# A change to a kernel

A Trainium2 kernel in Tile. Each change is traced through the code before it is run; then its result is given, and at the end why.

## The reference

~~~python
import numpy as np
def setup_inputs():
    batch, heads, seq, dim = 8, 12, 512, 64
    depth = int(np.log2(seq))
    return {
        "Q": np.random.randn(batch, heads, seq, dim).astype(np.float32),
        "K": np.random.randn(batch, heads, seq, dim).astype(np.float32),
        "V": np.random.randn(batch, heads, seq, dim).astype(np.float32),
    }
def reference(Q: np.ndarray, K: np.ndarray, V: np.ndarray) -> np.ndarray:
    batch, heads, seq, dim = Q.shape
    scale = 1.0 / np.sqrt(dim)
    mask = np.zeros((seq, seq))
    for i in range(seq):
        mask[i, i] = 1
        parent = i
        while parent > 0:
            parent = (parent - 1) // 2
            mask[i, parent] = 1
    scores = np.einsum('bhqd,bhkd->bhqk', Q, K) * scale
    scores = scores + (1 - mask) * (-1e9)
    weights = np.exp(scores - np.max(scores, axis=-1, keepdims=True))
    weights = weights / (np.sum(weights, axis=-1, keepdims=True) + 1e-10)
    return np.einsum('bhqk,bhkd->bhqd', weights, V).astype(np.float32)
import numpy as _np_drawn
_drawn = setup_inputs
def setup_inputs():
    _np_drawn.random.seed(105976188)
    return _drawn()
~~~

## The kernel

This version passes the check below.

~~~python
from contextlib import ExitStack
import numpy as np
import ml_dtypes
import concourse.bass as bass
import concourse.tile as tile
from concourse import bass_utils, mybir
from concourse._compat import with_exitstack
CODE = 2048.0
CODE_ROWS = 40
CODE_BITS = 16
NOUT = 10
BEHIND = 64
LANES = 8
COARSE = range(1, 12)
COARSE_K = range(1, 12)
BESIDE = {"K": range(3, 12), "Q": range(3, 12)}
K_BY_POOL = range(6, 12)
UNITS = (
    ("A", 0), ("B", 0), ("L", 3), ("L", 1), ("A", 3), ("B", 3),
    ("T", 0), ("T", 3), ("T", 2), ("T", 1),
    ("A", 2), ("B", 2), ("L", 0), ("L", 2), ("A", 1), ("B", 1),
)
ROWS = {"T": 0, "L": 32, "A": 64, "B": 96}
TOP = 6
TILE2 = (0, 12, 10, 2)
SELF = (2, 3, 2, 3)
ORDER = (2, 0, 3, 1)
PLACE = (1, 3, 0, 2)
def _psum_unit(u):
    return 9 * (u % 2) + u // 2
def _slot_layout(t):
    found = sorted((_psum_unit(u), ROWS[kind]) for u, (kind, s) in enumerate(UNITS) if s == t)
    return [r for _, r in found], [u for u, _ in found]
def _runs_layout(t):
    found = sorted(
        (u % 8 + 9 * (u < 8), ROWS[kind] // 32) for u, (kind, s) in enumerate(UNITS) if s == t
    )
    units, kinds = [p for p, _ in found], [k for _, k in found]
    for first in range(8):
        for x in range(-3, 4):
            for y in range(-3, 4):
                blocks = [first, first + y, first + x, first + x + y]
                if min(blocks) >= 0 and max(blocks) < 8 and [b % 4 for b in blocks] == kinds:
                    return units, (first, x, y)
    raise AssertionError(kinds)
def _nodes(u0):
    return np.concatenate(
        [4 * (ROWS[kind] + np.arange(32)) + t for kind, t in UNITS[u0:u0 + 4]]
    )
def _path(n):
    return [1.0 if c == "1" else -1.0 for c in bin(n + 1)[3:]]
def _mask_codes():
    k1 = np.zeros((64, 128), np.float32)
    q1 = np.zeros((64, 4, 128), np.float32)
    k2 = np.zeros((64, 128), np.float32)
    q2 = np.zeros((64, 4, 128), np.float32)
    for c, node in enumerate(_nodes(TOP)):
        path = _path(node)
        assert len(path) <= 7
        k1[:len(path), c] = np.array(path) * CODE
        k1[7, c] = -len(path) * CODE
    def bits(place):
        return np.array([1.0 if place >> n & 1 else -1.0 for n in range(5)])
    for c in range(128):
        block, place = divmod(c, 32)
        row = 5 * (block // 2)
        k2[row:row + 5, c] = bits(place) * CODE
        k2[10 + block, c] = CODE
    for t in range(4):
        for p in range(128):
            node = 4 * p + t
            path = _path(node)[:7]
            q1[:len(path), PLACE[t], p] = path
            q1[7, PLACE[t], p] = 1.0
            if p < 32:
                continue
            up = [node]
            while up[-1] > 0:
                up.append((up[-1] - 1) // 2)
            q2[10:14, PLACE[t], p] = -7.0
            tile_nodes = _nodes(TILE2[SELF[t] if p < 64 else t])
            found = [divmod(c, 32) for c in range(128) if tile_nodes[c] in up]
            assert len({block // 2 for block, _ in found}) == len(found)
            for block, place in found:
                row = 5 * (block // 2)
                q2[row:row + 5, PLACE[t], p] = bits(place)
                q2[10 + block, PLACE[t], p] = -5.0
    return np.concatenate([k1, q1.reshape(64, -1), k2, q2.reshape(64, -1)], axis=1)
EYE = ((0, 1, 2), (2, 3, 2), (6, -2, -1), (0, 3, 2), (1, 2, 1))
def _eye_twice():
    return np.concatenate([np.eye(128, dtype=np.float32)] * 2, axis=1)
@with_exitstack
def kernel_body(
    ctx: ExitStack,
    tc: tile.TileContext,
    Q: bass.AP,
    K: bass.AP,
    V: bass.AP,
    out: bass.AP,
):
    nc = tc.nc
    B, H, S, D = Q.shape
    P = nc.NUM_PARTITIONS
    assert S == 512 and D == 64 and P == 128 and (B * H) % 4 == 0
    scale = float(1.0 / np.sqrt(D))
    NH = B * H
    NQ = NH // 4
    NP = 2 * NQ
    KB, VB = 8, 16
    GP = KB // 2
    assert NH % VB == 0
    fp32 = mybir.dt.float32
    bf16 = mybir.dt.bfloat16
    AF = mybir.ActivationFunctionType
    ALU = mybir.AluOpType
    Qr = Q.rearrange("b h (p t) d -> p (b h) (t d)", t=4)
    Kr = K.rearrange("b h (p t) d -> p (b h) (t d)", t=4)
    Vr = V.rearrange("b h (p t) d -> p (b h) (t d)", t=4)
    Qc = Q.rearrange("b h (p s) d -> (b h p) (s d)", s=16)
    Kc = K.rearrange("b h (p s) d -> (b h p) (s d)", s=16)
    Or = out.rearrange("b h (p t) d -> p (b h) (t d)", t=4)
    perm_dram = nc.inline_tensor(_eye_twice().astype(ml_dtypes.bfloat16), name="tree_eye")
    code_dram = nc.inline_tensor(
        _mask_codes()[0:CODE_BITS].astype(ml_dtypes.bfloat16), name="tree_codes"
    )
    ctx.enter_context(tc.manual_schedule())
    consts = ctx.enter_context(tc.tile_pool(name="consts", bufs=1))
    loads = ctx.enter_context(tc.tile_pool(name="loads", bufs=3))
    beside = ctx.enter_context(tc.tile_pool(name="beside", bufs=2))
    vloads = ctx.enter_context(tc.tile_pool(name="vloads", bufs=3))
    work = ctx.enter_context(tc.tile_pool(name="work", bufs=2))
    etpool = ctx.enter_context(tc.tile_pool(name="etpool", bufs=3))
    small = ctx.enter_context(tc.tile_pool(name="small", bufs=4))
    opool = ctx.enter_context(tc.tile_pool(name="opool", bufs=NOUT))
    olast = ctx.enter_context(tc.tile_pool(name="olast", bufs=GP))
    psS = ctx.enter_context(tc.tile_pool(name="psS", bufs=1, space=bass.MemoryType.PSUM))
    psT = ctx.enter_context(tc.tile_pool(name="psT", bufs=1, space=bass.MemoryType.PSUM))
    psO = ctx.enter_context(tc.tile_pool(name="psO", bufs=1, space=bass.MemoryType.PSUM))
    ptile = consts.tile([P, 256], bf16)
    codes = consts.tile([P, 1280], bf16)
    qcoarse = consts.tile([P, 2, 4, 4, 32], bf16)
    mixed = consts.tile([P, 2, 4, 8, 4], bf16)
    first = {}
    for name, src in (("K", Kr), ("Q", Qr)):
        first[name] = olast.tile([P, 2, 4, D], fp32, name="ol")
    def first_load(eng, name, src):
        eng.dma_start(
            out=first[name][:, :, :, :].rearrange("p h t d -> p h (t d)"), in_=src[:, 0:2, :]
        )
    first_load(nc.sync, "K", Kr)
    nc.scalar.dma_start(out=ptile[:, :], in_=perm_dram.ap())
    first_load(nc.scalar, "Q", Qr)
    nc.vector.memset(codes[0:64, :], 0.0)
    nc.sync.dma_start(out=codes[0:CODE_BITS, :], in_=code_dram.ap())
    eye = ptile[:, 0:256]
    def eye_blocks(first, x, y, eye=eye):
        return bass.AP(
            eye.tensor, eye.offset + 32 * first,
            [list(eye.ap[0]), [32 * x, 2], [32 * y, 2], [1, 32]],
        )
    runs = [
        (units, eye_blocks(*blocks, mixed[:, :, :, :, :].rearrange("p n k r h -> p (n k r h)")))
        for units, blocks in map(_runs_layout, range(4))
    ]
    qperm, *perms = [eye_blocks(*e) for e in EYE]
    k1code = codes[:, 0:128]
    q1code = codes[:, 128:640]
    k2code = codes[:, 640:768]
    q2code = codes[:, 768:1280]
    idle = consts.tile([P, 512], bf16)
    nc.vector.memset(idle[:, :], 0.0)
    warm = small.tile([P, 1], fp32, name="warm")
    nc.vector.memset(warm[:, :], 0.0)
    nc.scalar.activation(out=warm[:, :], in_=warm[:, :], func=AF.Exp, scale=scale)
    nc.scalar.copy(out=codes[64:64 + CODE_ROWS, :], in_=codes[0:CODE_ROWS, :])
    NV = 2
    NE = 3
    vts, e2s = [], []
    for n in range(NE):
        e2_n = consts.tile([P, 2, 4, 128], bf16, name=f"e2_{n}")
        nc.vector.memset(e2_n[:, :, :, 0:32], 0.0)
        e2s.append(e2_n)
    for n in range(NV):
        vt_n = consts.tile([P, VB, 5, D + 2], bf16, name=f"vt{n}")
        nc.vector.memset(vt_n[:, :, :, D:D + 1], 1.0)
        vts.append(vt_n)
    def head(i, a):
        g, x = divmod(i, GP)
        return KB * g + GP * a + x if g in COARSE else 2 * i + a
    def eye_order():
        for n in range(2):
            src = eye[:, 0:128].rearrange("p (h k r) -> p k r h", h=4, k=4)
            nc.gpsimd.tensor_copy(out=mixed[:, n, :, :, :], in_=src)
    def code_order(rows):
        for n, code in enumerate((q1code, q2code)):
            src = code[rows:rows + CODE_ROWS, :].rearrange("r (t p x) -> r x t p", t=4, x=4)
            nc.gpsimd.tensor_copy(out=qcoarse[rows:rows + CODE_ROWS, n, :, :, :], in_=src)
    qsts, ksts, vsts = {}, {}, {}
    issued = {(name, h) for name in ("kst", "qst") for h in (0, 1)}
    qTs, kTs, kqps, obs, ets, ofs = {}, {}, {}, {}, {}, {}
    def load(kept, pool, name, size, src, h0, n):
        b = h0 // size
        issued.update((name, h) for h in range(h0, h0 + n))
        if b not in kept:
            kept[b] = pool.tile([P, size, 4, D], bf16, name=name)
        return nc.gpsimd.dma_start(
            out=kept[b][:, h0 % size:h0 % size + n, :, :].rearrange("p h t d -> p h (t d)"),
            in_=src[:, h0:h0 + n, :],
        )
    def load_coarse(kept, name, src, h0, n):
        assert n == KB
        issued.update((name, h) for h in range(h0, h0 + n))
        to = kept[h0 // KB] = loads.tile([P, 2, 16, D], bf16, name=name)
        return nc.gpsimd.dma_start(
            out=to[:, :, :, :].rearrange("p g s d -> p g (s d)"),
            in_=src[32 * h0:32 * (h0 + n), :].rearrange("(g r) c -> r g c", g=2),
        )
    def load_k(h0, n):
        if h0 // KB in COARSE_K:
            return load_coarse(ksts, "kst", Kc, h0, n)
        return load(ksts, loads, "kst", KB, Kr, h0, n)
    def load_q(h0, n):
        if h0 // KB in COARSE:
            return load_coarse(qsts, "qst", Qc, h0, n)
        return load(qsts, loads, "qst", KB, Qr, h0, n)
    def load_v(h0, n):
        return load(vsts, vloads, "vst", VB, Vr, h0, n)
    def spread(copy, o, part, h0, h1):
        vt, vst = vts[o % NV][:, :, :, :], vsts[o][:, :, :, :]
        assert all(("vst", VB * o + h) in issued for h in range(h0, h1))
        vt, vst = vt.bitcast(mybir.dt.uint32), vst.bitcast(mybir.dt.uint32)
        w = D // 2
        if part < 4:
            first, slot, step = ((2, 0, 3), (2, 2, -1), (1, 3, -3), (1, 1, 1))[part]
            src = vst[32:64, h0:h1, slot, :]
            src = bass.AP(
                src.tensor, src.offset, [list(src.ap[0]), list(src.ap[1]), [step * w, 2], [1, w]]
            )
            dst = vt[32 * part:32 * part + 32, h0:h1, first:first + 3:2, 0:w]
        elif part < 6:
            r = part - 4
            src = vst[64:128, h0:h1, r:3 + r:2, :]
            dst = vt[64 * r:64 * r + 64, h0:h1, 1 + r:4 + r:2, 0:w]
        else:
            j = part - 6
            src = vst[0:32, h0:h1, UNITS[TOP + j][1], :]
            dst = vt[32 * j:32 * j + 32, h0:h1, 0, 0:w]
        return copy(out=dst, in_=src)
    def spread_top(o, h0=0, h1=VB):
        for part in range(6, 10):
            spread(nc.gpsimd.tensor_copy, o, part, h0, h1)
        for part in ((), (4, 5), (4, 5), (4, 5, 2))[min(o, 3)]:
            spread(nc.gpsimd.tensor_copy, o, part, h0, h1)
    besides = {}
    def lay_beside(copy, name, g):
        kept = (ksts if name == "K" else qsts)[g]
        to = besides[name, g] = beside.tile([P, GP, 4, 2, D], bf16, name=f"{name}beside")
        dst = to[:, :, :, :, :].bitcast(mybir.dt.uint32)
        src = kept[:, :, :, :].bitcast(mybir.dt.uint32)
        if g not in COARSE:
            src = src.rearrange("p (x a) t w -> p x t a w", a=2)
        elif name == "Q" or g in COARSE_K:
            src = src.rearrange("p a s w -> p s a w")
        else:
            src = src.rearrange("p (a x) t w -> p (x t) a w", a=2)
        if g in COARSE:
            dst = dst.rearrange("p x t a w -> p (x t) a w")
        copy(out=dst, in_=src)
    def lay_q(g):
        lay_beside(nc.gpsimd.tensor_copy, "Q", g)
    def lay_early(g):
        lay_beside(nc.gpsimd.tensor_copy, "K", g)
    halves_of, every = [slice(64 * a, 64 * a + 64) for a in range(2)], slice(0, P)
    def turned(name, g, t, both, single):
        if g in BESIDE[name]:
            return [(every, both(besides[name, g]).rearrange("p a d -> p (a d)"))]
        return [(halves_of[a], single(a)) for a in range(2)]
    def transpose_one(dst, rows, units, src, perm):
        step = units[1] - units[0]
        if units[2] - units[1] == step:
            dst = dst[rows, units[0]:units[3] + 1:step, :]
        else:
            gap = units[2] - units[0]
            dst = dst[rows, units[0]:units[0] + 2 * gap, :].rearrange(
                "p (x y) c -> p x y c", x=2
            )[:, :, 0:2, :]
        nc.tensor.transpose(out=dst, in_=src, identity=perm)
    def transpose_keys(i, kqp, half):
        g, x = divmod(i, GP)
        assert all(("kst", head(i, a)) in issued for a in range(2))
        for t in range(4):
            for rows, src in turned(
                "K", g, t, lambda b: b[:, x, t, :, :], lambda a: ksts[g][:, head(i, a) % KB, t, :]
            ):
                transpose_one(kqp[:, half, :, :], rows, _slot_layout(t)[1], src, perms[t])
    def transpose_rows(i, x):
        g = i // GP
        for half in range(2):
            j = 2 * x + half
            for t, (units, perm) in enumerate(runs):
                for rows, src in turned(
                    "K", g, t, lambda b: b[:, j, t, :, :], lambda a: ksts[g][:, a, 4 * j + t, :]
                ):
                    dst = kqps[i][rows, half, units[0], :]
                    dst = bass.AP(
                        dst.tensor, dst.offset,
                        [list(dst.ap[0])] + [[32 * (u - units[0]), 2] for u in units[2:0:-1]] + [[1, 32]],
                    )
                    nc.tensor.transpose(out=dst, in_=src, identity=perm)
    def transpose_coarse(i):
        g, x = divmod(i, GP)
        kqps[i] = kqps[i - 1] if x == 3 else psT.tile([P, 2, 32, 32], bf16, name="kqp")
        if x < 2 and g in COARSE_K:
            assert all(("kst", h) in issued for h in range(KB * g, KB * g + KB))
            return transpose_rows(i, x)
        if x < 2:
            for half in range(2):
                transpose_keys(GP * g + 2 * x + half, kqps[i], half)
            return
        assert all(("qst", h) in issued for h in range(KB * g, KB * g + KB))
        for half in range(2):
            for y, t in enumerate(ORDER):
                four = 2 * x - 4 + half
                for rows, src in turned(
                    "Q", g, t, lambda b: b[:, four, t, :, :], lambda a: qsts[g][:, a, 4 * four + t, :]
                ):
                    u = 16 * half + y
                    dst = kqps[i][rows, x - 2, u:u + 13:4, :]
                    nc.tensor.transpose(out=dst, in_=src, identity=eye[:, 0:128])
    def transpose(i, halves=(0, 1)):
        g = i // GP
        if g in COARSE:
            return transpose_coarse(i)
        if 0 in halves:
            kqps[i] = psT.tile([P, 2, 32, 32], bf16, name="kqp")
            transpose_keys(i, kqps[i], 0)
        assert all(("qst", h) in issued for h in (2 * i, 2 * i + 1))
        for y, t in enumerate(ORDER if 1 in halves else ()):
            for rows, src in turned(
                "Q", g, t, lambda b: b[:, i % GP, t, :, :], lambda a: qsts[g][:, 2 * i % KB + a, t, :]
            ):
                units = [2 * y, 2 * y + 1, 2 * y + 9, 2 * y + 10]
                transpose_one(kqps[i][:, 1, :, :], rows, units, src, qperm)
    kqgs = {}
    def key_columns(i):
        whole = kqgs[i // GP][:, 0, :, :, :].rearrange("p x u c -> p (x u c)")
        return whole.rearrange("p (n j) -> p n j", j=16)
    def evac(i):
        g, x = divmod(i, GP)
        if x == 0 and g in COARSE_K:
            kqgs[g] = work.tile([P, 2, GP, 16, 32], bf16, name="kq")
        elif x == 0:
            kqgs[g] = work.tile([P, GP, 2, 16, 32], bf16, name="kq")
        if g in COARSE_K:
            dst = kqgs[g][:, 1, 2 * (x % 2):2 * (x % 2) + 2, :, :]
        elif g in COARSE:
            dst = kqgs[g][:, 2 * (x % 2):2 * (x % 2) + 2, x // 2, :, :]
        else:
            dst = kqgs[g][:, x, :, :, :]
        if g in COARSE and x >= 2:
            dst = kqgs[g][:, 1, :, :, :].rearrange("p k u c -> p (k u c)")
            src = kqps[i][:, :, :, :].rearrange("p k u c -> p (k u c)")
            return nc.vector.tensor_copy(out=dst, in_=src) if x == 3 else None
        if g in COARSE_K:
            src = kqps[i][:, :, 9, :]
            src = bass.AP(
                src.tensor, src.offset,
                [list(src.ap[0]), [-9 * 32, 2], [4, 64], [1024, 2], [1, 4]],
            )
            dst = key_columns(i)[:, :, 8 * x:8 * x + 8].rearrange("p (g n) (j h) -> p g n j h", g=2, j=2)
            return nc.vector.tensor_copy(out=dst, in_=src)
        src = kqps[i][:, :, 0:18, :]
        src = bass.AP(
            src.tensor, src.offset,
            [list(src.ap[0]), [1024, 2], [32, 8], [9 * 32, 2], [1, 32]],
        )
        nc.vector.tensor_copy(
            out=dst.rearrange("p k (x y) c -> p k x y c", y=2), in_=src
        )
    def keys(i, a, u):
        g, x = divmod(i, GP)
        if g in COARSE_K:
            whole = kqgs[g][64 * a:64 * a + 64, 0, :, :, :].rearrange("p x u c -> p (x u c)")
            return whole[:, 128 * u + x:128 * (u + 4):GP]
        return kqgs[g][64 * a:64 * a + 64, x, 0, u:u + 4, :].rearrange("p u c -> p (u c)")
    def columns(g, whole, lo, hi):
        whole = whole.rearrange("p (x c) -> p x c", x=4)
        if g in COARSE:
            return whole[:, :, lo // 4:hi // 4]
        return whole.rearrange("p x c -> p (x c)")[:, lo:hi]
    def queries(i, a, lo, hi):
        g, x = divmod(i, GP)
        rows = slice(64 * a, 64 * a + 64)
        if g in COARSE:
            every_four = kqgs[g][rows, 1, :, :, :] if g in COARSE_K else kqgs[g][rows, :, 1, :, :]
            return every_four[:, :, 4 * x:4 * x + 4, :].rearrange("p x t c -> p x (t c)")[
                :, :, lo // 4:hi // 4
            ]
        return kqgs[g][rows, x, 1, :, :].rearrange("p u c -> p (u c)")[:, lo:hi]
    def query_codes(i, a, n, lo, hi):
        g = i // GP
        rows = slice(64 * a, 64 * a + CODE_ROWS)
        if g in COARSE:
            whole = qcoarse[rows, n, :, :, :].rearrange("p x t c -> p (x t c)")
        else:
            whole = (q1code, q2code)[n][rows, :]
        return columns(g, whole, lo, hi)
    def scores1(i):
        g = i // GP
        sp = psS.tile([P, 2, 512], fp32, name="s1")
        for a in range(2):
            nc.tensor.matmul(
                out=columns(g, sp[:, a, :], 0, 512), lhsT=k1code[64 * a:64 * a + CODE_ROWS, :],
                rhs=query_codes(i, a, 0, 0, 512), start=True, stop=False,
            )
        for a in range(2):
            nc.tensor.matmul(
                out=columns(g, sp[:, a, :], 0, 512), lhsT=keys(i, a, TOP),
                rhs=queries(i, a, 0, 512), start=False, stop=True,
            )
        et = etpool.tile([P, 2, 4, 128], bf16, name="e1")
        if g in COARSE:
            dst = et[:, :, :, :].rearrange("p a t (c x) -> p a (t c) x", x=4)
            src = sp[:, :, :].rearrange("p a (x c) -> p a c x", x=4)
        else:
            dst = et[:, :, :, :].rearrange("p a t c -> p (a t c)")
            src = sp[:, :, :].rearrange("p a c -> p (a c)")
        nc.scalar.activation(out=dst, in_=src, func=AF.Exp, scale=scale)
        ets[i] = et
    def scores2(i):
        g = i // GP
        sp = psS.tile([P, 2, 4, 128], fp32, name="s2")
        flat = sp[:, :, :, :].rearrange("p a t c -> p a (t c)")
        for a in range(2):
            nc.tensor.matmul(
                out=columns(g, flat[:, a, :], 32, 512), lhsT=k2code[64 * a:64 * a + CODE_ROWS, :],
                rhs=query_codes(i, a, 1, 32, 512), start=True, stop=False,
            )
        for t, lo, hi in ((2, 32, 192), (0, 192, 256), (3, 288, 448), (1, 448, 512)):
            for a in range(2):
                nc.tensor.matmul(
                    out=columns(g, flat[:, a, :], lo, hi), lhsT=keys(i, a, TILE2[t]),
                    rhs=queries(i, a, lo, hi), start=False, stop=t == 1,
                )
        dst, src = e2s[i % NE][:, :, :, 32:128], sp[:, :, :, 32:128]
        if g in COARSE:
            src = sp[:, :, :, :].rearrange("p a x (t c) -> p a t c x", t=4)[:, :, :, 8:32, :]
            pieces = [
                (dst[:, a, :, :].rearrange("p t (c x) -> p t c x", x=4), src[:, a, :, :, :])
                for a in range(2)
            ]
        else:
            pieces = [
                (dst.rearrange("p a t c -> p (a t) c"), src.rearrange("p a t c -> p (a t) c"))
            ]
        for dst, src in pieces:
            nc.scalar.activation(out=dst, in_=src, func=AF.Exp, scale=scale)
    def values(i):
        if i < NP - 1:
            obs[i] = ob = psO.tile([P, 2, 512], fp32, name="ob")
        else:
            obs[i] = ob = psS.tile([P, 2, 512], fp32, name="s1")
        e1, e2, vt = ets[i], e2s[i % NE], vts[(2 * i // VB) % NV]
        def product(e, a, t, tile_v, lo=0, hi=128, **flags):
            nc.tensor.matmul(
                out=ob[lo:hi, a, 65 * t:65 * t + 65],
                lhsT=e[:, a, PLACE[t], lo:hi],
                rhs=vt[:, head(i, a) % VB, tile_v, 0:D + 1],
                **flags,
            )
        def halves(a):
            for t in (0, 1):
                product(e2, a, t, 1 + SELF[t], 0, 64, start=False, stop=t == 1)
                product(e2, a, t, 1 + t, 64, 128, start=False, stop=t == 1)
        for a in range(2):
            for t in range(4):
                product(e1, a, t, 0, start=t == 0, stop=False)
            for t in (2, 3):
                product(e2, a, t, 1 + t, start=False, stop=False)
            if i == NP - 1:
                halves(a)
        if i < NP - 1:
            for a in range(2):
                halves(a)
    def norm(i):
        g = i // GP
        if i >= NP - GP:
            ofs[i] = olast.tile([P, 2, 4, D], fp32, name="ol")
        elif i % GP == 0:
            ofs[g] = opool.tile([P, KB, 4, D], fp32, name="of")
        o4 = obs[i][:, :, 0:260].rearrange("p a (t c) -> p a t c", c=D + 1)
        rec = small.tile([P, 2, 4, 1], fp32, name="rec")
        first, last = head(i, 0) % KB, head(i, 1) % KB
        for a, n in ((0, 2),) if i < NP - 1 else ((0, 1), (1, 1)):
            nc.vector.reciprocal(out=rec[:, a:a + n, :, :], in_=o4[:, a:a + n, :, D:D + 1])
            if i >= NP - GP:
                dst = ofs[i][:, a:a + n, :, :]
            elif n == 2:
                dst = ofs[g][:, first:last + 1:last - first, :, :]
            nc.vector.tensor_tensor(
                out=dst,
                in0=o4[:, a:a + n, :, 0:D],
                in1=rec[:, a:a + n, :, :].to_broadcast([P, n, 4, D]),
                op=ALU.mult,
            )
    def store(eng, g):
        return eng.dma_start(
            out=Or[:, KB * g:KB * g + KB, :],
            in_=ofs[g][:, :, :, :].rearrange("p h t d -> p h (t d)"),
        )
    def store_pair(eng, i, a=0, n=2):
        h0, h1 = head(i, 0), head(i, 1)
        heads = slice(h0, h1 + 1, h1 - h0) if n == 2 else slice(head(i, a), head(i, a) + 1)
        return eng.dma_start(
            out=Or[:, heads, :],
            in_=ofs[i][:, a:a + n, :, :].rearrange("p h t d -> p h (t d)"),
        )
    def pool_program():
        K_BEFORE = {
            6: (load_k, 8 * KB, KB), 10: (spread_top, 5, 0, KB), 11: (store, nc.gpsimd, 5),
        }
        Q_BEFORE = {
            3: (load_k, 5 * KB, KB), 4: (load_k, 6 * KB, KB), 5: (spread_top, 3, 0, KB), 6: (spread_top, 3, KB, VB),
            9: (spread_top, 4, KB, VB), 10: (spread_top, 5, KB, VB),
        }
        ops = [
            (load_k, 2, 2), (load_q, 2, 2), (load_v, 0, 8), (load_k, 4, 4),
            (load_q, 4, 2), (load_q, 6, 2), (load_k, 8, 8), (load_q, 8, 8), (eye_order,),
            (load_v, 8, 8), (code_order, 0), (code_order, 64),
            (load_k, 16, 8), (load_q, 16, 8), (load_v, 16, 8),
            (load_k, 24, 8), (load_q, 24, 8), (load_v, 24, 8),
            (load_k, 32, 8), (spread_top, 0, KB, VB), (spread_top, 1, 0, KB),
            (load_v, 32, 8), (load_q, 32, 8), (load_k, 40, 8),
            (spread_top, 1, KB, VB),
        ]
        stored = 0
        for h in range(40, NH, KB):
            if h == 40:
                ops += [(load_v, h, KB), (load_q, h, KB)]
            else:
                ops += [(load_k, h, KB), (load_q, h, KB)]
            if h + KB < NH:
                ops.append((load_v, h + KB, KB))
            if h % VB == KB:
                ops.append((spread_top, h // VB, 0, KB))
            elif h >= 48:
                ops.append((spread_top, h // VB - 1, KB, VB))
            while KB * stored + KB + BEHIND <= h + KB:
                ops.append((store, nc.gpsimd, stored))
                stored += 1
        ops.append((spread_top, NH // VB - 1, KB, VB))
        ops += [(store, nc.gpsimd, q) for q in range(stored, NH // KB - 1)]
        ops += [(store_pair, nc.gpsimd, i) for i in (NP - 4, NP - 3)]
        for g in BESIDE["Q"]:
            if g in Q_BEFORE:
                ops.insert(ops.index(Q_BEFORE[g]), (lay_q, g))
                continue
            at = ops.index((load_q, KB * g, KB)) + 1
            behind = 0
            while behind < LANES:
                behind += {load_k: 1, load_q: 1, load_v: 1, store: 2, store_pair: 1}.get(ops[at][0], 0)
                at += 1
            ops.insert(at, (lay_q, g))
        for g in K_BY_POOL:
            before = K_BEFORE.get(g, (lay_q, g))
            ops.insert(ops.index(before), (lay_early, g))
        return ops
    def ready(op, i):
        f, args = op[0], op[1:]
        if f in (load_k, load_q):
            g = args[0] // KB - 3
            name = "K" if f is load_k else "Q"
            return (name, g) in besides if g in BESIDE[name] else done >= GP * (g + 1)
        if f in (code_order, eye_order):
            return True
        if f in (lay_q, lay_early):
            return done >= GP * (args[0] - 1)
        if f is load_v:
            return 2 * i >= args[0] + args[1] - 3 * VB
        if f is spread_top:
            return 2 * i >= VB * (args[0] + 1 - NV)
        if f is store_pair:
            return i > args[1]
        return i >= GP * (args[1] + 1)
    BY_VECTOR = {
        0: [(0, 0, 0, 8), (0, 7, 0, 8), (0, 2, 0, 8), (0, 6, 0, 8), (0, 9, 0, 4), (0, 3, 0, 8), (0, 8, 4, 8)],
        1: [(0, 4, 4, 8)],
        2: [(0, 1, 4, 8)],
        3: [(0, 4, 8, 16), (0, 5, 8, 16)],
        4: [(0, 3, 8, 16), (0, 0, 8, 16)],
        7: [(1, 1, 0, 8), (1, 3, 0, 8)],
        8: [(1, 0, 0, 8)],
        11: [(1, 1, 8, 16), (1, 3, 8, 16)],
        12: [(1, 0, 8, 16)],
        13: [(2, 2, 0, 8)],
        14: [(2, 3, 0, 8)],
        15: [(2, 0, 0, 8)],
        17: [(2, 2, 8, 16)],
        18: [(2, 3, 8, 16)],
        19: [(2, 0, 8, 16)],
    }
    BY_SCALAR = {
        0: [(0, 8, 0, 4), (0, 1, 0, 4), (0, 4, 0, 4), (0, 5, 0, 8)],
        2: [(0, 9, 4, 8)],
        4: [(0, 1, 8, 16), (0, 2, 8, 16)],
        8: [(1, 2, 0, 8)],
        12: [(1, 2, 8, 16)],
        15: [(2, 1, 0, 8)],
        18: [(2, 1, 8, 16)],
    }
    STEADY_VECTOR = {0: 0, 1: 1, 3: 3}
    STEADY_SCALAR = {}
    def spread_by(copy, table, steady, i):
        todo = list(table.get(i, []))
        for lead, h0 in ((4, 0), (0, 8)):
            o, j = divmod(i + lead, 8)
            if o >= 3 and o < NH // VB and j in steady:
                todo.append((o, steady[j], h0, h0 + 8))
        for args in todo:
            spread(copy, *args)
    program = pool_program()
    def pool(i):
        while program and ready(program[0], i):
            op = program.pop(0)
            op[0](*op[1:])
    def spin(name, n):
        pool, shape = (psS, [P, 2, 512]) if name == "s1" else (psO, [P, 2, 512])
        tile = pool.tile(shape, fp32, name=name)
        for _ in range(n):
            nc.tensor.matmul(
                out=tile[:, 0, :], lhsT=idle[:, 0:128], rhs=idle[:, :], start=True, stop=True
            )
    spin("s1", 9)
    for kept, name, src in ((ksts, "kst", "K"), (qsts, "qst", "Q")):
        kept[0] = loads.tile([P, KB, 4, D], bf16, name=name)
        nc.vector.tensor_copy(out=kept[0][:, 0:2, :, :], in_=first[src][:, :, :, :])
    EARLY = "X K S Q D0 A0 S X6 K X Q D1 V A1 T S V A2 T T D2 S V T T D3 A3 S T V D4 A4 S T V D5"
    TURNS = {7: 'S T L3 V', 8: 'S V T', 9: 'S T V T', 10: 'S T L4 V', 14: 'S T L5 V'}
    done, scored, valued = 1, 0, 0
    pool(-1)
    transpose(0)
    evac(0)
    def step(token):
        nonlocal done, scored, valued
        kind, n = token[0], token[1:]
        if kind == "S" and scored < NP:
            scores1(scored)
            scores2(scored)
            scored += 1
        if kind == "V" and valued < NP:
            values(valued)
            norm(valued)
            valued += 1
        if kind in "TK" and done < NP:
            transpose(done, (0, 1) if kind == "T" else (0,))
        if kind == "Q":
            transpose(done, (1,))
        if kind in "TQ" and done < NP:
            evac(done)
            done += 1
        if kind == "X":
            spin("s1" if valued else "ob", int(n or 2))
        if kind == "D":
            for args in BY_VECTOR.get(int(n), []):
                spread(nc.vector.tensor_copy, *args)
        if kind == "A":
            for args in BY_SCALAR.get(int(n), []):
                spread(nc.scalar.copy, *args)
        if kind == "L":
            lay_beside(nc.vector.tensor_copy, "K", int(n))
    for token in EARLY.split():
        step(token)
        if token[0] in "STVQ":
            pool(valued)
    for i in range(scored, NP + 1):
        turn = "S T V" if i not in TURNS else TURNS[i]
        for token in turn.split():
            step(token)
        spread_by(nc.vector.tensor_copy, BY_VECTOR, STEADY_VECTOR, i)
        spread_by(nc.scalar.copy, BY_SCALAR, STEADY_SCALAR, i)
        pool(valued)
        if i == NP - 1:
            store_pair(nc.sync, NP - 2)
    assert not program
    store_pair(nc.sync, NP - 1, 0, 1)
    store_pair(nc.scalar, NP - 1, 1, 1)
_INS = ['Q', 'K', 'V']
_OUTS = [((8, 12, 512, 64), 'float32')]
def kernel(**inputs):
    import numpy as _np
    import concourse.bacc as _bacc
    import concourse.tile as _tile
    from concourse import mybir as _mybir
    from concourse.bass_utils import run_bass_kernel_spmd as _run
    nc = _bacc.Bacc("TRN2", target_bir_lowering=False, num_devices=1)
    arrays, args = {}, []
    for name in _INS:
        a = _np.ascontiguousarray(inputs[name])
        if a.dtype.kind in "iu":
            a = a.astype(_np.int64)
        arrays[f"in_{name}_dram"] = a
        args.append(nc.dram_tensor(f"in_{name}_dram", a.shape, _mybir.dt.from_np(a.dtype), kind="ExternalInput").ap())
    for i, (shape, dtype) in enumerate(_OUTS):
        dt = _mybir.dt.from_np(_np.dtype(dtype))
        args.append(nc.dram_tensor(f"out_{i}_dram", shape, dt, kind="ExternalOutput").ap())
    with _tile.TileContext(nc) as tc:
        kernel_body(tc, *args)
    r = _run(nc, [arrays], core_ids=[0])
    got = tuple(r.results[0][f"out_{i}_dram"] for i in range(len(_OUTS)))
    return got[0]
~~~

## The check

Each version is built for the chip and then run in the instruction-level simulator with its race detector on. The run must end, and the outputs must be finite and agree with the reference within bounds. A version can fail by a data race, a semaphore race, a deadlock, NaN or inf, wrong values, a read of memory that it has not written, or a refusal by the build. The simulator fills memory that was never written with NaN and refuses most reads of bytes that still belong to an earlier tile. Tile gives a tile its slot at its first write; tiles of one tag take their slots in the order in which the code first writes them, while other ready work may be reordered; a deadlock over slots is found when the kernel is built. The race detector takes semaphore waits and drains, with what follows from them, as order. Queue order serves between TensorE's matmuls and transposes, except in the row-tile case below; on another engine it does not order a compute instruction's write after an earlier compute instruction's read, whatever the distance. It also counts as data races, when nothing orders them, two engines on one PSUM bank and 32-partition quadrant, reads included; two matmuls from different row tiles of one tiling mode into one bank and quadrant; and two Pool instructions in which different Q7 cores both read or both write the same 16 partitions, the cores being counted from each operand's start partition. A wait on an engine's compute instruction covers its earlier compute instructions. Most reads of SBUF or PSUM bytes last written under another tensor's name are refused, padding included.

## Change 1, to the kernel above

~~~diff
--- before.py
+++ after.py
@@ -14,7 +14,7 @@
 COARSE = range(1, 12)
 COARSE_K = range(1, 12)
 BESIDE = {"K": range(3, 12), "Q": range(3, 12)}
-K_BY_POOL = range(6, 12)
+K_BY_POOL = range(3, 12)
 UNITS = (
     ("A", 0), ("B", 0), ("L", 3), ("L", 1), ("A", 3), ("B", 3),
     ("T", 0), ("T", 3), ("T", 2), ("T", 1),
@@ -246,6 +246,9 @@
             src = vst[0:32, h0:h1, UNITS[TOP + j][1], :]
             dst = vt[32 * j:32 * j + 32, h0:h1, 0, 0:w]
         return copy(out=dst, in_=src)
+    def low_nodes(h0, h1):
+        for part in range(6, 10):
+            spread(nc.gpsimd.tensor_copy, 0, part, h0, h1)
     def spread_top(o, h0=0, h1=VB):
         for part in range(6, 10):
             spread(nc.gpsimd.tensor_copy, o, part, h0, h1)
@@ -517,6 +520,7 @@
         )
     def pool_program():
         K_BEFORE = {
+            3: (load_v, 4 * KB, KB), 4: (spread_top, 2, 0, KB), 5: (spread_top, 2, KB, VB),
             6: (load_k, 8 * KB, KB), 10: (spread_top, 5, 0, KB), 11: (store, nc.gpsimd, 5),
         }
         Q_BEFORE = {
@@ -526,7 +530,7 @@
         ops = [
             (load_k, 2, 2), (load_q, 2, 2), (load_v, 0, 8), (load_k, 4, 4),
             (load_q, 4, 2), (load_q, 6, 2), (load_k, 8, 8), (load_q, 8, 8), (eye_order,),
-            (load_v, 8, 8), (code_order, 0), (code_order, 64),
+            (load_v, 8, 8), (low_nodes, 0, 8), (code_order, 0), (code_order, 64),
             (load_k, 16, 8), (load_q, 16, 8), (load_v, 16, 8),
             (load_k, 24, 8), (load_q, 24, 8), (load_v, 24, 8),
             (load_k, 32, 8), (spread_top, 0, KB, VB), (spread_top, 1, 0, KB),
@@ -571,7 +575,7 @@
             g = args[0] // KB - 3
             name = "K" if f is load_k else "Q"
             return (name, g) in besides if g in BESIDE[name] else done >= GP * (g + 1)
-        if f in (code_order, eye_order):
+        if f in (code_order, eye_order, low_nodes):
             return True
         if f in (lay_q, lay_early):
             return done >= GP * (args[0] - 1)
@@ -583,29 +587,29 @@
             return i > args[1]
         return i >= GP * (args[1] + 1)
     BY_VECTOR = {
-        0: [(0, 0, 0, 8), (0, 7, 0, 8), (0, 2, 0, 8), (0, 6, 0, 8), (0, 9, 0, 4), (0, 3, 0, 8), (0, 8, 4, 8)],
-        1: [(0, 4, 4, 8)],
-        2: [(0, 1, 4, 8)],
+        0: [(0, 0, 0, 8), (0, 2, 0, 8), (0, 3, 0, 8)],
+        1: [(0, 1, 0, 8), (0, 4, 0, 8)],
         3: [(0, 4, 8, 16), (0, 5, 8, 16)],
         4: [(0, 3, 8, 16), (0, 0, 8, 16)],
-        7: [(1, 1, 0, 8), (1, 3, 0, 8)],
+        7: [(1, 1, 0, 8)],
         8: [(1, 0, 0, 8)],
-        11: [(1, 1, 8, 16), (1, 3, 8, 16)],
+        11: [(1, 1, 8, 16)],
         12: [(1, 0, 8, 16)],
-        13: [(2, 2, 0, 8)],
-        14: [(2, 3, 0, 8)],
+        14: [(2, 2, 0, 8)],
         15: [(2, 0, 0, 8)],
         17: [(2, 2, 8, 16)],
-        18: [(2, 3, 8, 16)],
         19: [(2, 0, 8, 16)],
     }
     BY_SCALAR = {
-        0: [(0, 8, 0, 4), (0, 1, 0, 4), (0, 4, 0, 4), (0, 5, 0, 8)],
-        2: [(0, 9, 4, 8)],
+        0: [(0, 5, 0, 8)],
         4: [(0, 1, 8, 16), (0, 2, 8, 16)],
+        7: [(1, 3, 0, 8)],
         8: [(1, 2, 0, 8)],
+        11: [(1, 3, 8, 16)],
         12: [(1, 2, 8, 16)],
+        13: [(2, 3, 0, 8)],
         15: [(2, 1, 0, 8)],
+        17: [(2, 3, 8, 16)],
         18: [(2, 1, 8, 16)],
     }
     STEADY_VECTOR = {0: 0, 1: 1, 3: 3}
@@ -634,8 +638,8 @@
     for kept, name, src in ((ksts, "kst", "K"), (qsts, "qst", "Q")):
         kept[0] = loads.tile([P, KB, 4, D], bf16, name=name)
         nc.vector.tensor_copy(out=kept[0][:, 0:2, :, :], in_=first[src][:, :, :, :])
-    EARLY = "X K S Q D0 A0 S X6 K X Q D1 V A1 T S V A2 T T D2 S V T T D3 A3 S T V D4 A4 S T V D5"
-    TURNS = {7: 'S T L3 V', 8: 'S V T', 9: 'S T V T', 10: 'S T L4 V', 14: 'S T L5 V'}
+    EARLY = "X K S Q D0 S A0 X4 T D1 S V T S V T T V T T D3 A3 S T V D4 A4 S T V D5"
+    TURNS = {8: 'S V T', 9: 'S T V T'}
     done, scored, valued = 1, 0, 0
     pool(-1)
     transpose(0)
~~~

### Trace

1. Hunks in order.
- `K_BY_POOL` 6..11 → 3..11: `lay_early` (Pool copy `kst` → tag `Kbeside`, pool `beside`, bufs 2) now also for g = 3, 4, 5.
- `low_nodes`: Pool copies of `spread` parts 6–9, o = 0, `vst` → `vt0`.
- `K_BEFORE` gains keys 3, 4, 5: positions in `ops`.
- `ops` gains `(low_nodes, 0, 8)` after `(load_v, 8, 8)`.
- `ready`: `low_nodes` always ready.
- `BY_VECTOR`, `BY_SCALAR`: `spread` parts change key and engine; `vt0`, `vt1`.
- `EARLY` reordered; `TURNS` loses 7, 10, 14 with L3, L4, L5; counters `done`, `scored`, `valued`; PSUM tags `kqp`, `s1`, `s2`, `ob`.

2. Do the `K_BEFORE` targets exist? `(load_v, 32, 8)` is in the first list. In the loop, h = 40 has `h % VB == KB`, giving `(spread_top, 2, 0, 8)`; h = 48 gives `(spread_top, 2, 8, 16)`. All three `index` calls succeed. The program from `(load_k, 32, 8)` on reads: k32, top(0,8,16), top(1,0,8), layK3, v32, layQ3 or q32 onward. `Q_BEFORE[3]` is `(load_k, 40, 8)`, whose first occurrence follows q32, so: layK3, v32, q32, layQ3, k40, top(1,8,16), v40, q40, v48, layK4, top(2,0,8), layQ4, k48, q48, v56, layK5, top(2,8,16), k56.

3. New `EARLY` by hand, start (done, scored, valued) = (1, 0, 0).
X; K: keys of pair 1; S → scored 1; Q → done 2; D0; S → scored 2; A0; X4; T → done 3; D1; S → 3; V → valued 1; T → done 4; S → 4; V → 2; T → done 5; T → done 6; V → valued 3; T → done 7; T → done 8; D3; A3 (no key 3 in `BY_SCALAR`); S → 5; T → done 9; V → 4; D4; A4; S → 6; T → done 10; V → 5; D5 (empty).
End state (10, 6, 5). The old string ends at (10, 7, 6): S seven times, V six times. The main loop now starts at i = 6.
Each S follows its evac: scores of pair 3 need done ≥ 4, met; pair 4 (coarse group 1) needs done ≥ 8, met. scored − valued peaks at 2, within `NE = 3` and `etpool` bufs 3.

4. Spin. `X4` has valued = 0, so tag `ob`; nine, two and four matmuls, each `start=True, stop=True`, on an `ob` or `s1` tile written before any real one. No reader, no slot cycle.

5. `kqp` slot: K allocates `kqps[1]` after `evac(0)`; Q fills half 1 and evacuates; the next T allocates after that. Same pattern as a plain T, closed by `evac(done)` in the Q step.

6. When is `low_nodes` emitted relative to `values(0)`? `ready` for `load_k`/`load_q` has `g = args[0] // KB - 3`, condition `done >= GP * (g + 1)`. For h < 8: g = −3, −8; h = 8: −4; h = 16: 0; all true. `load_v` at i = −1: `-2 >= 16 - 48` true. So `pool(-1)` runs through v8, `low_nodes`, both `code_order`, k16, q16, v16 (−2 ≥ −24), and stops at k24 (done ≥ 4). `low_nodes` reads `vsts[0]` heads 0–7, loaded by `(load_v, 0, 8)`; the assert on `issued` holds. It is emitted before any V. Tile orders the reads of `vt0` after it.

7. Are the new Pool copies legal? `src = vst[0:32, ...]`, `dst = vt[32 * j:32 * j + 32, h0:h1, 0, 0:w]`, uint32, SBUF only. Each operand has 32 partitions, so cores 0 and 1 counted from each start. All four read `vst[0:32]` with the same cores on the same 16 partitions; writes go to disjoint partitions. The next Pool instruction, `code_order`, touches `codes` and `qcoarse`, so it shares no bytes with them. The preceding `eye_order` touches `ptile`, `mixed`: no shared bytes either. No core conflict among the four. The ones column of `vt0` at element 64 lies outside `0:w` (32 words = elements 0–63).

8. Coverage of `vt0`, heads 0–7, before the first V. Parts 6–9: `low_nodes`. D0: 0, 2, 3. A0: 5. D1: 1, 4. All ten precede V at token 12. Heads 8–15: needed by `values(4)` (`head` = 8 + 4a + x), the last V in `EARLY`. D3: 4, 5; D4: 3, 0; A4: 1, 2; parts 6–9 by top(0,8,16). Is that emitted in time? k24 at done 4, q24, v24 (needs 2i ≥ −16). k32: g = 1, needs done ≥ 8, reached at the fourth late T, `pool(3)` follows. top(0,8,16): 2i ≥ −16; top(1,0,8): 2i ≥ 0. Emitted before `values(4)`. layK3 needs `done >= GP * 2` = 8, met in the same call; `ksts[3]` was loaded. v32: 6 ≥ −8. q32: done ≥ 8. layQ3: 8. k40: g = 2, needs done ≥ 12; program stops.

9. Main loop counters. i = 6: S → 7, T → done 11, V → valued 6. i = 7: done 12, valued 7; `pool` releases k40, top(1,8,16), v40, q40, v48 (14 ≥ 8), layK4 (done ≥ 12). top(2,0,8) needs 2i ≥ 16. i = 8 `S V T`: scores pair 8 (needs done ≥ 12, met), valued 8, done 13: transpose(12) needs `besides["K", 3]`, present. i = 9: scores 9, done 14, valued 9, done 15. After step i ≥ 9: scored i + 1, valued i, done i + 6. Old code: i = 7 gave done 11, valued 7; i = 8 done 12; i = 9 done 14; so done = i + 5. The new `done` runs one ahead, as `EARLY` lost one S and one V but no net transposition.

10. Does the lead break the `kq` slots? `work` has bufs 2; `kqgs[g]` is first written in `evac(4g)`, taking the slot of `kqgs[g − 2]`, whose last readers are the scores of pair 4(g − 2) + 3 = 4g − 5. In step i ≥ 10, T handles done = i + 5; for 4g = i + 5, S in the same step scored pair i = 4g − 5 beforehand. Just met. g = 2: `evac(8)` at scored 5, needs pair 3, met. g = 3: `evac(12)` at i = 8, scored 9, met. No cycle.

11. Asserts and lookups on the lead. transpose(16) at i = 11 needs `besides["K", 4]` (step 9) ; transpose(18) needs Q4: layQ4 follows top(2,0,8), released at valued 8 (i = 8), done ≥ 12. k48 needs `("K", 3)`, q48 `("Q", 3)`, v56 needs 2i ≥ 16: all at i = 8. layK5 needs done ≥ 16: i = 10. transpose(20) at i = 15. Group g's lay needs done ≥ 4(g − 1); its transposition now comes at i = 4g − 5, when `pool` last saw valued 4g − 6.
g = 6: layK6 precedes k64, after top(3,0,8) (2i ≥ 32, valued ≥ 16) and store 0; transpose(24) at valued 18. Met. g = 7: default, before layQ7, placed after 8 lanes behind q56: v64, store 0 (2), k64, q64, v72, store 1 (2) = 8. Preceding conditions: v72 needs 2i ≥ 32, top(3,8,16) 32, store 1 i ≥ 8; done ≥ 24. Met by 22. g = 8: after q64: v72, st1, k72, q72, v80, then top(4,0,8) (valued ≥ 24), st2: needed by 26. Met. g = 9: layK9 before top(4,8,16), after v88 (2i ≥ 48); needed by 30. g = 10: before top(5,0,8), after q88; done ≥ 36 at i = 30, needed at 35. g = 11: after top(5,8,16) (valued ≥ 32), done ≥ 40 at i = 34, needed at 39. All present.

12. `Kbeside` slots: layK5 reuses K3's slot at done ≥ 16, after transposes 12, 13. `kst` slot for k48 follows layK3. Closed by `ready`.

13. `spread_by` at step i now sees valued i as before (i ≥ 7). Key 7, 8 finish `vt1` heads 0–7 (1, 3, 0, 2; 4–9 Pool) before `values(8)` at i = 9. Keys 11, 12 finish heads 8–15 before `values(12)` at i = 13. The tables' copies of o = 2 heads 0–7 overwrite `vt0` from i = 13, after `values(3)`: 3, 2, 0, 1 by i = 15, needed at 17. Heads 8–15: keys 17–19 give 2, 3, 1, 0, needed at 21. Scalar copies of part 3 move uint32 as the Scalar parts 1, 2 do with the same `src` form, 32 partitions to quadrant 3. Keys 4, 5 are not repeated and key 6 is empty.

14. The tail: loop to i = 48 gives valued 48, scored capped at 48; the program empties. No fault found. The riskiest point is the one-step lead of `done` on the two `kq` slots, closed by S preceding T in `"S T V"`. The forecast is a pass.

Verdict before the run: it passes the check (chance of passing: 80 in 100).

### Result

The version passed the check.

## Why change 1 passed

A near version read memory that it had not written, or went out of bounds:

~~~text
RuntimeError: Attempt to read data for sbuf tensor kq_396 (id: 37) accessed memory that's uninitialized
~~~

From that version to this one:

~~~diff
--- before.py
+++ after.py
@@ -15,5 +15,5 @@
 COARSE_K = range(1, 12)
 BESIDE = {"K": range(3, 12), "Q": range(3, 12)}
-K_BY_POOL = range(6, 12)
+K_BY_POOL = range(3, 12)
 UNITS = (
     ("A", 0), ("B", 0), ("L", 3), ("L", 1), ("A", 3), ("B", 3),
@@ -521,4 +521,5 @@
     def pool_program():
         K_BEFORE = {
+            3: (load_v, 4 * KB, KB), 4: (spread_top, 2, 0, KB), 5: (spread_top, 2, KB, VB),
             6: (load_k, 8 * KB, KB), 10: (spread_top, 5, 0, KB), 11: (store, nc.gpsimd, 5),
         }
@@ -587,27 +588,29 @@
         return i >= GP * (args[1] + 1)
     BY_VECTOR = {
- 0: [(0, 0, 0, 8), (0, 2, 0, 8), (0, 3, 0, 8)],
- 1: [(0, 1, 0, 8), (0, 4, 0, 8)],
- 3: [(0, 4, 8, 16), (0, 5, 8, 16)],
+        0: [(0, 0, 0, 8), (0, 2, 0, 8), (0, 3, 0, 8)],
+        1: [(0, 1, 0, 8), (0, 4, 0, 8)],
+        3: [(0, 4, 8, 16), (0, 5, 8, 16)],
         4: [(0, 3, 8, 16), (0, 0, 8, 16)],
-        7: [(1, 1, 0, 8), (1, 3, 0, 8)],
+        7: [(1, 1, 0, 8)],
         8: [(1, 0, 0, 8)],
-        11: [(1, 1, 8, 16), (1, 3, 8, 16)],
+        11: [(1, 1, 8, 16)],
         12: [(1, 0, 8, 16)],
-        13: [(2, 2, 0, 8)],
-        14: [(2, 3, 0, 8)],
+        14: [(2, 2, 0, 8)],
         15: [(2, 0, 0, 8)],
         17: [(2, 2, 8, 16)],
-        18: [(2, 3, 8, 16)],
         19: [(2, 0, 8, 16)],
-}
+    }
     BY_SCALAR = {
- 0: [(0, 5, 0, 8)],
- 4: [(0, 1, 8, 16), (0, 2, 8, 16)],
+        0: [(0, 5, 0, 8)],
+        4: [(0, 1, 8, 16), (0, 2, 8, 16)],
+        7: [(1, 3, 0, 8)],
         8: [(1, 2, 0, 8)],
+        11: [(1, 3, 8, 16)],
         12: [(1, 2, 8, 16)],
+        13: [(2, 3, 0, 8)],
         15: [(2, 1, 0, 8)],
+        17: [(2, 3, 8, 16)],
         18: [(2, 1, 8, 16)],
-}
+    }
     STEADY_VECTOR = {0: 0, 1: 1, 3: 3}
     STEADY_SCALAR = {}
@@ -636,6 +639,6 @@
         kept[0] = loads.tile([P, KB, 4, D], bf16, name=name)
         nc.vector.tensor_copy(out=kept[0][:, 0:2, :, :], in_=first[src][:, :, :, :])
-    EARLY = "X K S Q D0 S A0 X4 T D1 S V T S V T V T S V T T D3 A3 S T V D4 A4 S T V "
-    TURNS = {7: 'S T L3 V', 8: 'S V T', 9: 'S T V T', 10: 'S T L4 V', 14: 'S T L5 V'}
+    EARLY = "X K S Q D0 S A0 X4 T D1 S V T S V T T V T T D3 A3 S T V D4 A4 S T V D5"
+    TURNS = {8: 'S V T', 9: 'S T V T'}
     done, scored, valued = 1, 0, 0
     pool(-1)
~~~

The weak place is the position of each `S` in `EARLY` against the `T` that fills its queries. The rule comes from the code. For a group in `COARSE`, `evac` writes the query half `kqgs[g][:, 1, :, :, :]` once, at the group's last pair: `nc.vector.tensor_copy(out=dst, in_=src) if x == 3 else None`. Pair 4 opens group 1, so `queries(4, ...)` needs `evac(7)`, that is `done` = 8. Tile draws dependencies from access history in trace order, so a read traced before its writer waits for nothing.

In this version `... S V T T V T T D3 A3 S`: `done` is 4 at the fourth `S`, and four `T` bring it to 8 before the fifth `S`, which scores pair 4. The starting kernel also reached 8 before its fifth `S`.

The near version has `... S V T V T S`: two `T` only, so `done` = 6 at the fifth `S`. `evac(4)` and `evac(5)` have written the key half, and the query half is unwritten. The message names tensor `kq_396` but no instruction; by this count the first read of unwritten `kq` bytes is the matmul with `rhs=queries(i, a, 0, 512)` in `scores1(4)`. Behaviour on a chip: not run.

The trace in hindsight. Step 3 decided it: "pair 4 ... needs done ≥ 8, met".
False steps:
- Step 3, "old string ends at (10, 7, 6)": it ends at (10, 6, 5).
- Step 3, "peaks at 2": the third `S` precedes the first `V`, so 3, exactly `NE`.
- Step 9, "done = i + 5 ... runs one ahead": the old code also gives i + 6. Step 14's "one-step lead" is not new.
- Step 11, layK6 "after ... store 0": store 0 comes at h = 64, after k64. The lanes behind q56 are v64, k64, q64, v72, store 0, k72, q72; behind q64 the stores are 0 and 1.

Step 13 rested on analogy for the Scalar copies of part 3.

To carry over. When a hand-written issue order is reshuffled, run its counters token by token for the old and the new string, and check each consumer against the step that really writes its operand, above all where a buffer is filled once per group and not once per item.
